# A change to a kernel

A Trainium2 kernel in raw Bass. Each change is traced through the code before it is run; then its result is given, and at the end why.

## The inputs

From the reference program:

~~~python
D_MODEL = 1024
BATCH = 1
SEQ = 512
DEPTH = 1
D_POOL = D_MODEL
POOL_GROUPS = 4
POOL_GROUP_DIM = D_POOL // POOL_GROUPS
POOL_WINDOWS = (2, 4, 8, 16)
D_MLSTM = D_MODEL
MLSTM_HEADS = 4
HEAD_DIM = D_MLSTM // MLSTM_HEADS
N_DIRS = 2
CONV_WIDTH = 5
CHUNK = 128
N_BRANCHES = 2
EPS = 1e-6
NEG_INIT = -1e30
SPLIT_SIZES = (D_POOL, D_POOL, D_MLSTM, D_MLSTM, D_MLSTM, D_MLSTM, D_MLSTM,
               2 * N_DIRS * MLSTM_HEADS, D_MODEL, D_MODEL)
D_IN = 2 * D_POOL + 5 * D_MLSTM + 2 * N_DIRS * MLSTM_HEADS + N_BRANCHES * D_MODEL
DEPTH_2 = 2
HEAD_DIM_2 = 64
A_Q_HEADS = 6
A_KV_HEADS = 2
WINDOW = 128
B_HEADS = 6
MOBA_BLOCK = 256
MOBA_TOPK = 3
MOBA_Q_CHUNK = 64
C_HEADS = 12
FOX_Q_BLOCK = 128
MEM_HEADS = 4
MEM_LEN = 256
EVEN_MIX = (A_Q_HEADS + B_HEADS + MEM_HEADS) * HEAD_DIM_2
ODD_MIX = (C_HEADS + MEM_HEADS) * HEAD_DIM_2
EVEN_IN = sum(EVEN_SPLIT)
ODD_IN = sum(ODD_SPLIT)
N_ALIBI = A_Q_HEADS + B_HEADS
NEG = -1e30
SCALE = HEAD_DIM_2 ** -0.5
def setup_inputs(seed=0):
    out = dict(first_inputs(seed))
    for name, value in second_inputs(seed + 1).items():
        if name != "x":
            out[name + "_2"] = value
    return out
def setup_inputs(seed=0):
    import zlib
    import numpy as np
    out = dict(_drawn_inputs(seed))
    spreads = {}
    factors = {'conv_qk_b': 8.0,
     'b_igate': 8.0,
     'e_norm_2': 8.0,
     'e_qk_norm_2': 8.0,
     'e_sinks_2': 5.937,
     'e_mem_norm_2': 8.0,
     'o_norm_2': 8.0,
     'o_qk_norm_2': 8.0,
     'o_mem_norm_2': 8.0}
    for name, (base, spread) in spreads.items():
        noise = np.random.default_rng([zlib.crc32(name.encode()), seed]).standard_normal(out[name].shape)
        drawn = base * np.exp(spread * noise) if base else spread * noise
        out[name] = __import__('jax').numpy.asarray(drawn.astype(out[name].dtype))
    for name, factor in factors.items():
        out[name] = (out[name] * factor).astype(out[name].dtype)
    return out
~~~

## The kernel

This version passes the check below. Parts that the changes do not touch are left out, as marked.

~~~python
from collections import namedtuple
from contextlib import ExitStack
import numpy as np
import concourse.bass as bass
from concourse import mybir
F32 = mybir.dt.float32
F32R = mybir.dt.float32r
BF16 = mybir.dt.bfloat16
ACT = mybir.ActivationFunctionType
ALU = mybir.AluOpType
AX = mybir.AxisListType
P = 128
D = 1024
KT = D // P
S = 512
TT = S // P
# ... lines 17 to 55 left out
Job = namedtuple("Job", "t k0 keys q k bias v sink slot")
# ... lines 57 to 92 left out
def hybrid_block_then_two_attention_layers(nc, A, vecs_d, consts_d, out):
    stack = ExitStack()
    with stack:
        base = (nc.sbuf_base + 63) // 64 * 64
        K = 1024
        def at(name, shape, offset, dt=F32):
            return nc.alloc_sbuf_tensor_at(name, shape, dt, offset=base + offset)
        def sem(name):
            return stack.enter_context(nc.semaphore(name))
# ... lines 102 to 105 left out
        op_hi = at("op_hi", [P, KT, S], OP, F32R)
        op_lo = at("op_lo", [P, KT, S], OP + 16 * K, F32R)
# ... lines 108 to 145 left out
        qk_hi = [[at(f"{n}_hi{h}", [P, 2, S], place, F32R) for n, place in zip("qk", pair)] for h, pair in enumerate(places)]
# ... lines 147 to 170 left out
        prT = [[at(f"prT{L}{i}", [P, S], place) for i, place in enumerate(places)] for L, places in enumerate((
# ... lines 172 to 178 left out
        acc = stack.enter_context(nc.psum_tensor("acc", [P, 4, S], F32))
# ... lines 180 to 256 left out
        nm_ready = sem("nm_ready")
        pr_ready = sem("pr_ready")
        prT_ready = sem("prT_ready")
        prT_copied = sem("prT_copied")
        ri_ready = sem("ri_ready")
        norm_ready = sem("norm_ready")
# ... lines 263 to 298 left out
        def wait_unit_done(eng, n):
            if n in FIRST_HALVES:
                eng.wait_ge(first_half_done, FIRST_HALVES[n])
            else:
                eng.wait_ge(acc_ready, UNIT_DONE[n])
        def wide_bank(a, t):
            return acc[:, 2 * ((a + t // 2) % 2) + t % 2, :]
        BY_POOL = {plan["gates"][0], plan["o_f"][0], plan["o_qk"][0]}
        for name in ("e_z", "e_out", "o_z", "o_out"):
            BY_POOL.update(range(plan[name][0], plan[name][0] + 4))
        GW = 64
        def splits(n):
            return sum((m in BY_POOL) == (n in BY_POOL) for m in range(n + 1))
        IN_HALVES = [plan["u"][0], plan["e_qk"][0]]
        def wait_first_half_split(eng, n):
            if n in IN_HALVES:
                eng.wait_ge(w_split_half, IN_HALVES.index(n) + 1)
            else:
                wait_split(eng, n)
        def wait_split(eng, n):
            eng.wait_ge(w_split_pool if n in BY_POOL else w_split, splits(n))
        def wview(w):
            return w.rearrange("(k p) n -> p k n", p=P)
        W1 = wview(A["w_in"][0])
        E_IN, O_IN = wview(A["e_w_in_2"][0]), wview(A["o_w_in_2"][0])
        raw3 = raw[:, :, :].rearrange("p s (k c) -> p s k c", k=KT)
        raw4 = raw[:, :, :].rearrange("p s (k c) -> p s k c", k=KT // 2)
        def heads_tiles(h):
            return slice(2 * h, 2 * h + 2), slice(KT + 2 * h, KT + 2 * h + 2)
        def piece(d, j):
            lo, hi = (P * j, S) if d == 0 else (0, P * (j + 1))
            return lo, hi, slice(PROB_AT[d, j], PROB_AT[d, j] + hi - lo)
        def tr_bank(k):
            return aux[:, k % 4, :]
        def first_bank(k):
            return acc[:, k, :] if k < 4 else aux[:, k - 4, :]
        FIRST_BANKS = [(plan[name + "_z"][1]) % 2 for name in "eo"]
        def logit_pair(L, p):
# ... lines 337 to 343 stand in the diff
        ROW_TILES = (0, 3, 1, 2)
        JOBS = [[], []]
        for j in range(A_HEADS // 2):
            for t in ROW_TILES:
                for kv in range(2):
                    h = j + kv * (A_HEADS // 2)
                    k0 = max(t - 1, 0)
                    JOBS[0].append(Job(t, k0, P * (t + 1 - k0), (j, HD2 * kv), (3, HD2 * kv),
                                       ("window", h, SLOPES[h]), HD2 * kv, h, kv))
        for j in range(B_HEADS // 2):
            for t in ROW_TILES:
                for e in range(2):
                    h = 2 * j + e
                    JOBS[0].append(Job(t, 0, P * (t + 1), (4 + j, HD2 * e), (7 + j, HD2 * e),
                                       ("dist", A_HEADS + h, SLOPES[A_HEADS + h]), P + HD2 * h, None, e))
        for j in range(C_HEADS // 2):
            for t in ROW_TILES:
                for e in range(2):
                    h = 2 * j + e
                    JOBS[1].append(Job(t, 0, P * (t + 1), (j, HD2 * e), (6 + j, HD2 * e), ("forget", h, 1.0),
                                       HD2 * h, None, h % 3))
        for L, q0 in enumerate((10, 12)):
            for j in range(M_HEADS // 2):
                for t in ROW_TILES:
                    for e in range(2):
                        h = 2 * j + e
                        JOBS[L].append(Job(t, 0, MEM, (q0 + j, HD2 * e), (j, HD2 * e), None,
                                           HD2 * h, None, e))
        assert len(JOBS[0]) == len(JOBS[1]) == 4 * 2 * KT
        PAIRS = [list(zip(jobs[0::2], jobs[1::2])) for jobs in JOBS]
        NP = len(PAIRS[0])
        NQ = NP // 2
        def z_due(i):
            return i // 2 - 1 if i >= 2 and i % 2 == 0 and i // 2 <= KT else None
        def out_due(i):
            return (i - 3) // 2 if i >= 3 and i % 2 and (i - 3) // 2 < KT else None
        def pr_slot(p, e):
            return 2 * (p % 3) + e
        @block.sync
        def _(sp):
# ... lines 384 to 503 left out
            def spread(h):
                if h >= 3:
                    last = max(i for i, job in enumerate(JOBS[1]) if job.bias is not None and job.bias[1] == h - 3)
                    sp.wait_ge(nm_ready, len(JOBS[0]) + last + 1)
# ... lines 508 to 582 left out
        def _(act):
# ... lines 584 to 614 left out
            def root(c):
                act.wait_ge(rssq_ready, seen["rssq"])
                nc.scalar.activation(small[:, c:c + 1], small[:, c:c + 1], ACT.Sqrt, scale=1.0 / D,
                                     bias=small[:, 14:15]).then_inc(rsd_ready, 1)
# ... lines 619 to 628 left out
            def evac(a, s, half, dst, func, **kw):
                act.wait_ge(acc_ready, a * 2 + 1 + half)
                ins = nc.scalar.activation(dst, acc[:, 2 * s + half:2 * s + half + 1, :], func, **kw)
                if half:
                    ins.then_inc(acc_free, 1)
            def stage(name, dst, func, bias=None):
                n0, a0, units = plan[name]
                act.wait_ge(acc_free, a0)
                for u in range(units):
                    for half in range(2):
                        j = u * 2 + half
                        kw = {} if bias is None else {"bias": V(bias[0], j + bias[1])}
# ... lines 641 to 645 left out
            for t in (0, 1, 3):
# ... lines 647 to 649 left out
                if t == 1:
                    act.wait_ge(xsq_by_vector, 1)
                    nc.scalar.activation(small[:, 2:3], small[:, 2:3], ACT.Sqrt, scale=1.0 / D,
                                         bias=small[:, 14:15]).then_inc(rsd_ready, 1)
# ... lines 654 to 656 left out
            def softplus_of_minus_abs(src, tmp):
                step(nc.scalar.activation(tmp, src, ACT.Abs))
                step(nc.scalar.activation(tmp, tmp, ACT.Exp, scale=-1.0))
                nc.scalar.activation(tmp, tmp, ACT.Ln, bias=1.0).then_inc(gate_exp, 1)
            n0, a0, units = plan["u"]
            act.wait_ge(acc_free, a0)
            for u in range(units):
# ... lines 664 to 669 left out
                if u:
                    for j in (2 * u - 2, 2 * u - 1):
                        head(win_t[:, j % 4, :], op_hi[:, j, :])
            for j in (2 * units - 2, 2 * units - 1):
                head(win_t[:, j % 4, :], op_hi[:, j, :])
            stage("za", zaT, ACT.Silu)
            n0, _, _ = plan["mix"]
            for j in range(KT):
                head(mixT[:, j, :], op_hi[:, j, :])
# ... lines 679 to 695 left out
            def qk_silu(u):
                for half in range(2):
                    j = u * 2 + half
                    act.wait_ge(conv_ready, j + 1)
                    nc.scalar.activation(qkT[:, j:j + 1, :], cacc[:, j % 4:j % 4 + 1, :], ACT.Silu,
                                         bias=V("conv_b", j)).then_inc(silu_ready, 1)
# ... lines 702 to 709 left out
            def rows_of_values(a, dst, cols, mid):
                for t in range(TT):
                    act.wait_ge(acc_ready, 2 * a + t + 1)
                    out_, src = dst[:, t, cols], wide_bank(a, t)
                    if dst is v_hi:
# ... lines 715 to 717 left out
                    if dst is v_hi:
# ... lines 719 to 747 left out
            for h in range(HEADS):
# ... lines 749 to 772 left out
                step(nc.scalar.activation(small[:, 4:8], small[:, 0:4], ACT.Ln, scale=1.0 / HD, bias=small[:, 14:15]))
# ... lines 774 to 778 left out
                for half in range(2):
                    act.wait_ge(acc_ready, 2 * a + 1 + half)
                    bank = acc[:, 2 * (a % 2) + half, :]
# ... lines 782 to 785 left out
            for j in range(KT):
                head(ogT[:, j, :], op_hi[:, j, :])
# ... lines 788 to 816 left out
            for t in range(TT):
# ... lines 818 to 820 left out
                nc.scalar.activation(small[:, 4 + t:5 + t], stats[:, 5, 2 * t + 1:2 * t + 2], ACT.Sqrt, scale=1.0 / D,
                                     bias=stats[:, 5, 2 * t:2 * t + 1]).then_inc(post_sd, 1)
# ... lines 823 to 827 left out
            def head_norm_squares(a, half, cols, ahead=0):
# ... lines 829 to 832 left out
                nc.scalar.activation(hn_sq[:, n % 2, 0:cols], acc[:, 2 * (a % 2) + half, 0:cols], ACT.Square).then_inc(sq_ready, 1)
            def head_norm_rsqrt(cols):
                n0 = seen["hn"]
                for n in (n0, n0 + 1):
# ... lines 837 to 839 left out
                    nc.scalar.activation(hn_rs[:, n % 2, 0:cols], aux[:, n % 2, 0:cols], ACT.Ln, scale=1.0 / HD2,
                                         bias=small[:, 14:15]).then_inc(ln_done, 1)
# ... lines 842 to 845 left out
            def value_rows(a, dst, tiles, u):
                act.wait_ge(acc_free, a)
                for half in range(2):
                    act.wait_ge(acc_ready, 2 * a + 1 + half)
                    src = acc[:, 2 * (a % 2) + half, :]
# ... lines 851 to 858 left out
            for L, name in enumerate("eo"):
# ... lines 860 to 880 left out
                        head_norm_squares(a0 + u, half, S, 2 if u else 0)
                    weight_heads(n0 + u + 2)
                    if u:
                        head_norm_rsqrt(S)
                    if L and u == 2:
                        act.wait_ge(gate_rows, 2)
                        softplus_of_minus_abs(frow[0:C_HEADS, 0, :], frow[0:C_HEADS, 1, :])
                n0, a0, units = plan[name + "_v"]
                weight_heads(n0 + 2)
                head_norm_rsqrt(S)
                rows_of_values(a0, vv, slice(0, WIDE), n0 + 3)
                if L:
                    value_rows(a0 + 2, vv, TT, 2)
                weight_heads(n0 + units + 1)
                az = plan[name + "_z"][1]
                pairs = PAIRS[L]
                def half_of_z(hu):
                    act.wait_ge(acc_ready, 2 * az + hu + 1)
                    if hu >= 2:
                        act.wait_ge(lo_ready, 32 + 8 * L + hu - 1)
                    nc.scalar.activation(zT[:, hu % 2, :], z_bank, ACT.Tanh, scale=0.5).then_inc(th_ready, 1)
                def probabilities_of(p):
                    for e, job in enumerate(pairs[p]):
                        i = 2 * p + e
                        act.wait_ge(nm_ready, 2 * pairs_done + i + 1)
                        tile = pr[:, pr_slot(p, e), 0:job.keys + (job.sink is not None)]
                        if job.bias is None and pairs_done + p >= 3:
                            act.wait_ge(prT_ready, pairs_done + p - 2)
                        nc.scalar.activation(tile, tile if job.bias is not None else logit_bank(L, p, e)[:, 0:job.keys], ACT.Exp,
                                             scale=-1.0, bias=stats[:, 1, i:i + 1],
                                             accum_out=stats[:, 2, i:i + 1]).then_inc(pr_ready, 1)
                def normalised(p):
                    act.wait_ge(ri_ready, pairs_done + p + 1)
                    for e, job in enumerate(pairs[p]):
                        tile = pr[:, pr_slot(p, e), 0:job.keys]
                        nc.scalar.activation(tile, tile, ACT.Copy,
                                             scale=stats[:, 4, 2 * p + e:2 * p + e + 1]).then_inc(norm_ready, 1)
# ... lines 918 to 927 stand in the diff
                        j = out_due(i)
                        head(zT[:, j % 2, :], op_hi[:, j, :])
                    if i < NQ:
                        normalised(2 * i)
                        probabilities_of(2 * i + 1)
                pairs_done += NP
                if L == 0:
                    squares(memrow, memn, MT, 20, lambda t: act.wait_ge(mem_in, 32))
                    heads_of_transposes("o_mem", memT[1][0], MEM, tiles=range(4))
                    weight_heads(plan["o_mem"][0])
                    heads_of_transposes("o_mem", memT[1][0], MEM, tiles=range(4, KT))
        @block.vector
        def _(dve):
            step = Steps(dve, dve_step)
            seen = {"rssq": 0, "rsd": 0, "tr": 0, "t": 0, "lo": 0, "hn": 0, "arg": 0, "unit": 0}
            v = nc.vector
            def weight_rests(upto):
                while seen["unit"] <= min(upto, UNITS - 1):
                    n = seen["unit"]
                    seen["unit"] += 1
                    if n in BY_POOL:
                        continue
                    slot = n % SLOTS
                    if n in IN_HALVES:
                        dve.wait_ge(w_hi_half, IN_HALVES.index(n) + 1)
                        half = slice(0, SLOT // 2)
                        v.tensor_tensor(wlo[:, slot, half], raw[:, slot, half], whi[:, slot, half].bitcast(F32),
                                        ALU.subtract).then_inc(w_split_half, 1)
                        if n == plan["e_qk"][0]:
                            return
                        weight_rest_second_half(n)
                        continue
                    dve.wait_ge(w_hi, splits(n))
                    v.tensor_tensor(wlo[:, slot, :], raw[:, slot, :], whi[:, slot, :].bitcast(F32),
                                    ALU.subtract).then_inc(w_split, 1)
            def weight_rest_second_half(n):
                slot, half = n % SLOTS, slice(SLOT // 2, SLOT)
# ... lines 965 to 1006 left out
            v.tensor_scalar(G(0), acc[0:64, 0, :], vecs[0:64, at_:at_ + 1], None, ALU.add)
            v.tensor_scalar(G(1), acc[64:128, 0, :], vecs[64:128, at_:at_ + 1], None, ALU.add).then_inc(acc_free, 1)
# ... lines 1009 to 1012 left out
            for g, w in enumerate(WINDOWS):
                dve.wait_ge(acc_free, a0 + g + 1)
                for j in (2 * g, 2 * g + 1):
# ... lines 1016 to 1033 left out
                    if j:
                        rest(win_t[:, (j - 1) % 4, :], op_hi[:, j - 1, :], op_lo[:, j - 1, :])
                    if j % 2 == 0:
                        weight_rests(n0 + g + 2)
            rest(win_t[:, (KT - 1) % 4, :], op_hi[:, KT - 1, :], op_lo[:, KT - 1, :])
# ... lines 1039 to 1063 left out
            for g in range(4):
                s = (a0 + g) % 2
                dve.wait_ge(acc_ready, 2 * (a0 + g + 1))
                for half in range(2):
                    j = 2 * g + half
                    tile_written(v.scalar_tensor_tensor(mixT[:, j, :], acc[:, 2 * s + half, :], V("pool_scale", j),
# ... lines 1070 to 1077 left out
            for j in range(KT):
                rest(mixT[:, j, :], op_hi[:, j, :], op_lo[:, j, :])
# ... lines 1080 to 1088 left out
            for u in range(units):
                for half in range(2):
                    dve.wait_ge(acc_ready, u * 2 + 2 * a0 + 1 + half)
                    m = mergedT[:, 2 * u + half, :]
                    ins = v.tensor_tensor(m, acc[:, 2 * ((a0 + u) % 2) + half, :], m, ALU.mult)
# ... lines 1094 to 1174 left out
            for h in range(HEADS):
# ... lines 1176 to 1201 left out
                for half in range(2):
                    dve.wait_ge(zb_ready, 2 * h + half + 1)
                    og = ogT[:, 2 * h + half, :]
                    ins = v.tensor_tensor(og, acc[:, 2 * (a % 2) + half, :], og, ALU.mult)
# ... lines 1206 to 1215 left out
            for j in range(KT):
                rest(ogT[:, j, :], op_hi[:, j, :], op_lo[:, j, :])
# ... lines 1218 to 1221 left out
            for u in range(units):
                for half in range(2):
                    j = 2 * u + half
                    dve.wait_ge(acc_ready, 2 * (a0 + u) + 1 + half)
                    ins = v.tensor_tensor(gbT[:, j, :], acc[:, 2 * ((a0 + u) % 2) + half, :], gbT[:, j, :], ALU.mult)
# ... lines 1227 to 1268 left out
            def head_norm_raw(a, half, dst, split_now=True):
# ... lines 1270 to 1272 left out
                ins = v.tensor_copy(dst, acc[:, 2 * (a % 2) + half, 0:dst.shape[-1]])
# ... lines 1274 to 1289 left out
            done = 0
            for L, name in enumerate("eo"):
# ... lines 1292 to 1304 left out
                if L:
# ... lines 1306 to 1309 left out
                    step(v.tensor_copy(R(0), acc[32:32 + C_HEADS, 2 * (a % 2), :]))
                    v.scalar_tensor_tensor(R(0), acc[0:C_HEADS, 2 * (a % 2), :], vecs[0:C_HEADS, VC["o_bf"]:VC["o_bf"] + 1],
# ... lines 1312 to 1341 left out
                pairs = PAIRS[L]
                az = plan[name + "_z"][1]
                def reciprocals(k):
                    dve.wait_ge(pr_ready, 2 * (done + k + 1))
                    i = 2 * k
                    v.reciprocal(stats[:, 4, i:i + 2], stats[:, 2, i:i + 2]).then_inc(ri_ready, 1)
                def biased(p, e):
                    job = pairs[p][e]
                    if done + p >= 3:
                        dve.wait_ge(prT_ready, done + p - 2)
                    dve.wait_ge(logit_ready, done + p + 1)
                    kind, h, slope = job.bias
                    least = stats[:, 1, 2 * p + e:2 * p + e + 1]
                    scale, start = 1.0, -FLOOR
                    if kind == "forget":
                        if job.t == 0:
                            dve.wait_ge(csum_in[job.slot], 16 * (h // 3 + 1))
                        bias = csum_all[:, job.slot, 0:job.keys]
                    else:
                        full = masks2[:, 0:S] if kind == "dist" else masks2[:, S + P:S + P + 2 * WIN]
                        bias = full[:, full.shape[-1] - job.keys:]
                        scale = slope
                    if job.sink is not None:
                        start = V("sinks", job.sink)
                        if e == 0:
                            at_ = VC["sinks"] + job.sink
                            v.tensor_copy(pr[:, pr_slot(p, 0):pr_slot(p, 0) + 2, job.keys],
                                          vecs[:, at_:at_ + A_HEADS // 2 + 1:A_HEADS // 2])
                    v.tensor_tensor_reduce(out=pr[:, pr_slot(p, e), 0:job.keys], in0=logit_bank(L, p, e)[:, 0:job.keys],
                                           in1=bias, scale=scale, scalar=start,
                                           op0=ALU.add, op1=ALU.min, accum_out=least).then_inc(nm_ready, 1)
                def least_of_pair(p):
                    dve.wait_ge(logit_ready, done + p + 1)
                    b = logit_pair(L, p)
                    v.tensor_reduce(stats[:, 1, 2 * p:2 * p + 2], acc[:, b:b + 2, 0:pairs[p][0].keys], AX.X,
                                    ALU.min).then_inc(nm_ready, 2)
                def turned(k):
                    dve.wait_ge(prT_ready, done + k + 1)
# ... lines 1380 to 1386 stand in the diff
                    tile = zT[:, hu % 2, :]
                    ins = v.scalar_tensor_tensor(tile, tile, 1.0, z_bank, ALU.add, ALU.mult)
                    if hu % 2 == 0:
                        ins.then_inc(z_half, 1)
                    else:
                        if hu == 1:
                            dve.wait_ge(acc_free, az)
                        ins.then_inc(acc_free, 1)
                def gated_out(j):
                    dve.wait_ge(o_ready, done + TT * (j + 1))
                    if j % 2:
                        dve.wait_ge(acc_free, az + j // 2 + 1)
                    else:
                        dve.wait_ge(z_half, 4 * L + j // 2 + 1)
                    tile_written(v.scalar_tensor_tensor(zT[:, j % 2, :], out_bank, 0.5, zT[:, j % 2, :],
                                                        ALU.mult, ALU.mult))
                for i in range(NQ + 2):
                    A, B = 2 * i, 2 * i + 1
                    if 2 <= i:
# ... lines 1406 to 1419 stand in the diff
                        turned(A - 2)
                    if i < NQ:
                        reciprocals(A)
                    if i < NQ:
                        if pairs[B][0].bias is None:
                            least_of_pair(B)
                        else:
                            for e in range(2):
                                biased(B, e)
                    if out_due(i) is not None:
                        j = out_due(i)
                        rest(zT[:, j % 2, :], op_hi[:, j, :], op_lo[:, j, :])
                done += NP
                if L == 0:
                    normalise(memrow, memn, MT, 20)
                _, a0, _ = plan[name + "_out"]
                def residual(c, t):
                    a = a0 + 2 * c
                    dve.wait_ge(acc_ready, 2 * a + t + 1)
                    rows = xrow[:, t, WIDE * c:WIDE * c + WIDE]
                    ins = v.tensor_tensor(rows, wide_bank(a, t), rows, ALU.add)
                    if t % 2:
                        ins.then_inc(acc_free, 1)
                    elif c and L == 0:
                        ins.then_inc(x_rows, 1)
                    elif c and t == 2:
                        ins.then_inc(last_rows, 1)
                    if t % 2 and c and L == 0:
                        dve.wait_ge(acc_free, a + t // 2 + 1)
                        dve.sem_inc(x_rows, 1)
                for t in range(TT):
                    residual(0, t)
                if L == 0:
                    rests_of_transposes("o_mem", *memT[1], MEM, tiles=range(4))
                    weight_rests(plan["o_mem"][0])
                    rests_of_transposes("o_mem", *memT[1], MEM, tiles=range(4, KT))
                for t in range(TT):
                    residual(1, t)
# ... lines 1458 to 1464 left out
        def _(pe):
            seen = {"xn": 0, "tr": 0, "hn": 0}
            mm = nc.tensor.matmul
            def product(out_, w_hi_, w_lo_, x_hi, x_lo, first, last):
                mm(out_, w_hi_, x_hi, start=first, stop=False)
                mm(out_, w_hi_, x_lo, start=False, stop=False)
                return mm(out_, w_lo_, x_hi, start=False, stop=last)
# ... lines 1472 to 1475 left out
            def by_channels(n, a, s, b, x_hi, x_lo, cols=S):
                unit_waits(n, a)
                for half in range(2):
                    channel_half(s, b, half, x_hi, x_lo, cols, None, n)
            def channel_half(s, b, half, x_hi, x_lo, cols=S, tiles_split=None, n=None):
                for k in range(KT):
                    if tiles_split is not None and half == 0:
                        next_tile(tiles_split, k)
                    if half == 0 and k == KT // 2 and n in IN_HALVES:
                        wait_split(pe, n)
                    c = k * UC + half * P
                    ins = product(acc[:, 2 * b + half, 0:cols], whi[:, s, c:c + P], wlo[:, s, c:c + P],
                                  x_hi[:, k, :], x_lo[:, k, :], k == 0, k == KT - 1)
                ins.then_inc(acc_ready, 1)
            def by_rows(n, a, s, b, x_hi, x_lo, tiles=TT):
                unit_waits(n, a)
                per = tiles // 2
                for t in range(tiles):
                    out_ = acc[:, 2 * b + t // per, UC * (t % per):UC * (t % per) + UC]
                    for k in range(KT):
                        ins = product(out_, x_hi[:, k, P * t:P * t + P], x_lo[:, k, P * t:P * t + P],
                                      whi[:, s, k * UC:k * UC + UC], wlo[:, s, k * UC:k * UC + UC], k == 0, k == KT - 1)
                    if t % per == per - 1:
                        ins.then_inc(acc_ready, 1)
            def wide_product(n, a, t, k, x_hi, x_lo):
                s, c = n % SLOTS, WIDE * (k % 4)
                return product(wide_bank(a, t), x_hi[:, k, P * t:P * t + P], x_lo[:, k, P * t:P * t + P],
                               whi[:, s, c:c + WIDE], wlo[:, s, c:c + WIDE], k == 0, k == KT - 1)
            def wide_rows(n, a, x_hi, x_lo, between=None):
                for kh in range(2):
                    wait_split(pe, n + kh)
                    for t in range(TT):
                        if kh == 0 and t % 2 == 0:
                            pe.wait_ge(acc_free, a + t // 2 - 1)
                        for k in range(4 * kh, 4 * kh + 4):
                            ins = wide_product(n + kh, a, t, k, x_hi, x_lo)
                        if kh:
                            ins.then_inc(acc_ready, 1)
                    if kh == 0:
# ... lines 1515 to 1521 stand in the diff
                    pe.wait_ge(lo_ready, rests_before + k + 1)
# ... lines 1523 to 1528 stand in the diff
                    if k == 3:
                        ins.then_inc(first_half_done, 1)
            def rows_stage(name, x_hi, x_lo, rests_before, with_memory, first=0):
                n0, a0, units = plan[name]
                rows_as_tiles_come(n0, a0, x_hi, x_lo, rests_before, range(first, KT))
                if with_memory:
                    memory_transposes(range(4))
                wide_rows(n0 + 2, a0 + 2, x_hi, x_lo, (lambda: memory_transposes(range(4, KT))) if with_memory else None)
            def stage(name, kind, x_hi, x_lo):
                n0, a0, units = plan[name]
                for u in range(units):
                    kind(n0 + u, a0 + u, (n0 + u) % SLOTS, (a0 + u) % 2, x_hi, x_lo)
            def row_transpose(t, k):
                return nc.tensor.transpose(aux[:, k % 4, P * t:P * t + P], xnrow[:, t, P * k:P * k + P], ident[:])
            def next_tile(before, k):
                if 1 <= k and k + 3 < KT:
                    for t in range(TT):
                        ins = row_transpose(t, k + 3)
                    ins.then_inc(tr_ready, 1)
                pe.wait_ge(tr_lo, before + k + 1)
            def memory_transposes(tiles):
                if tiles[0] == 0:
                    seen["xn"] += MT
                    pe.wait_ge(xn_ready, seen["xn"])
                for k in tiles:
                    pe.wait_ge(tr_lo, seen["tr"] - 3)
                    for t in range(MT):
                        ins = nc.tensor.transpose(aux[:, k % 4, P * t:P * t + P], memn[:, t, P * k:P * k + P], ident[:])
                    ins.then_inc(tr_ready, 1)
                    seen["tr"] += 1
            pe.wait_ge(ident_in, 16)
            for n in range(WARM):
                nc.tensor.transpose(first_bank(0)[:, 0:P], ident[:], ident[:])
            for t in range(TT):
                seen["xn"] += 1
                pe.wait_ge(xn_ready, seen["xn"])
                for k in range(KT):
# ... lines 1566 to 1570 left out
            for k in range(KT):
                pe.wait_ge(tr_lo, k + 1)
                ins = product(acc[:, 0, :], whi[:, 0, P * k:P * k + P], wlo[:, 0, P * k:P * k + P],
# ... lines 1574 to 1579 left out
            for g in range(4):
                unit_waits(n, a0 + g)
                for m in range(2):
                    for kk in range(2):
                        c = (2 * g + kk) * UC + P * m
                        ins = product(acc[:, 2 * ((a0 + g) % 2) + m, :], whi[:, n % SLOTS, c:c + P], wlo[:, n % SLOTS, c:c + P],
                                      op_hi[:, 2 * g + kk, :], op_lo[:, 2 * g + kk, :], kk == 0, kk == 1)
# ... lines 1587 to 1593 left out
            stage("pa", by_channels, op_hi, op_lo)
# ... lines 1595 to 1604 left out
            def score_tiles(h, tiles):
                pe.wait_ge(qk_split, 2 * (h + 1))
                (q_hi, k_hi), (q_lo, k_lo) = qk_hi[h], (qk_lo[:, tiles_, :] for tiles_ in heads_tiles(h))
                for j in tiles:
                    keys = slice(P * j, P * j + P)
                    if j >= 2:
                        pe.wait_ge(p_ready, TT * h + j - 1)
                    for kk in range(2):
                        ins = product(aux[:, 2 + j % 2, :], k_hi[:, kk, keys], k_lo[:, kk, keys],
                                      q_hi[:, kk, :], q_lo[:, kk, :], kk == 0, kk == 1)
                    ins.then_inc(s_ready, 1)
            def values(h):
# ... lines 1617 to 1619 left out
                for t in range(TT):
                    if t >= 2:
                        pe.wait_ge(hb_ready, TT * h + t - 1)
                    for d in range(2):
                        keys = range(0, t + 1) if d == 0 else range(t, TT)
                        for j in keys:
# ... lines 1626 to 1630 left out
                            mm(out_, p_hi, values_hi, start=j == keys[0], stop=False)
                            mm(out_[:, 0:HD], p_hi, v_lo[h][:, j, :], start=False, stop=False)
                            ins = mm(out_, prob_lo[:, at_:at_ + P], values_hi, start=False, stop=j == keys[-1])
# ... lines 1634 to 1668 left out
            stage("pb", by_channels, op_hi, op_lo)
# ... lines 1670 to 1678 left out
            done = 0
            for L, name in enumerate("eo"):
# ... lines 1681 to 1696 left out
                for t in range(MT):
                    if t:
                        first_transposes(range(TT))
                    for k in range(KT):
                        c = k * UC
                        ins = product(acc[:, 2 * (a % 2) + t, 0:UC], memT[L][0][:, k, P * t:P * t + P],
# ... lines 1703 to 1707 left out
                if L:
# ... lines 1709 to 1711 left out
                    def first_product(k):
# ... lines 1713 to 1717 left out
                        ins = product(acc[:, 2 * (a0 % 2), :], whi[:, n0 % SLOTS, c:c + P], wlo[:, n0 % SLOTS, c:c + P],
# ... lines 1719 to 1721 left out
                    for k in range(KT):
                        next_tile(split_before, k)
                        w = whi[:, n % SLOTS, GW * k:GW * k + GW]
                        mm(acc[0:GW, 2 * (a % 2), :], w, ht_hi[:, k, :], start=k == 0, stop=False)
                        ins = mm(acc[0:GW, 2 * (a % 2), :], w, ht_lo[:, k, :], start=False, stop=k == KT - 1)
# ... lines 1727 to 1749 left out
                    sum_squares(S)
                    sum_squares(S)
                wide_rows(n0, a0, ht_hi, ht_lo, last_norms)
                if L:
                    by_rows(n0 + 2, a0 + 2, (n0 + 2) % SLOTS, (a0 + 2) % 2, ht_hi, ht_lo)
                def z_product(i):
                    u, half, k = i // (2 * KT), i // KT % 2, i % KT
                    n0, a0, _ = plan[name + "_z"]
                    n, a = n0 + u, a0 + u
                    if k == 0 and half == 0:
                        wait_split(pe, n)
                        if u:
                            pe.wait_ge(acc_free, a)
                    if k == 0 and half:
                        pe.wait_ge(z_half, 4 * L + u + 1)
                    c = k * UC + half * P
                    ins = product(z_bank, whi[:, n % SLOTS, c:c + P], wlo[:, n % SLOTS, c:c + P],
                                  ht_hi[:, k, :], ht_lo[:, k, :], k == 0, k == KT - 1)
                    if k == KT - 1:
                        ins.then_inc(acc_ready, 1)
                pairs = PAIRS[L]
                n_out, a_out, _ = plan[name + "_out"]
                pe.wait_ge(acc_free, plan[name + "_z"][1] - 1)
                pe.wait_ge(hn_done, seen["hn"])
                def logits(p):
                    first = pairs[p][0]
                    forget = first.bias is not None and first.bias[0] == "forget"
                    ends = [c for c in range(2 * P, first.keys, 2 * P)] + [first.keys]
                    if forget and first.keys - P not in [0] + ends:
                        ends.insert(-1, first.keys - P)
                    c = 0
                    for end in ends:
                        for e, job in enumerate(pairs[p]):
                            (qt, qp), (kt_, kp) = job.q, job.k
                            k0 = P * job.k0
                            ins = mm(logit_bank(L, p, e)[:, c:end], qk[qp:qp + HD2, qt, P * job.t:P * job.t + P],
                                     (mkT if job.bias is None else qk)[kp:kp + HD2, kt_, k0 + c:k0 + end],
                                     start=not forget, stop=not forget or end == first.keys)
                        c = end
                    ins.then_inc(logit_ready, 1)
                def causal(p):
                    if p == 1:
                        pe.wait_ge(acc_free, plan[name + "_z"][1])
                    if p >= 2:
                        pe.wait_ge(nm_ready if pairs[p - 2][0].bias is not None else pr_ready, 2 * (done + p - 1))
                    for e, job in enumerate(pairs[p]):
# ... lines 1796 to 1807 stand in the diff
                    pe.wait_ge(prT_copied, done + k + 1)
                    job = pairs[k][0]
                    j, nb = k // TT, job.keys // P
                    if job.t == 0 and (L or j):
                        pe.wait_ge(t_ready, 32 + 8 * L + j)
                    for b in range(nb):
                        for e, one in enumerate(pairs[k]):
                            ins = mm(out_bank[HD2 * e:HD2 * e + HD2, P * job.t:P * job.t + P],
                                     (mv if job.bias is None else vv)[:, job.k0 + b, one.v:one.v + HD2],
                                     prT[L][2 * (k % 2) + e][:, P * b:P * b + P], start=b == 0, stop=b == nb - 1)
                    ins.then_inc(o_ready, 1)
                for i in range(NQ + 2):
                    if 0 < i < NQ:
                        causal(2 * i)
                        causal(2 * i + 1)
                        logits(2 * i)
                        logits(2 * i + 1)
                    elif i == 0:
                        causal(0)
                        logits(0)
                        causal(1)
                        logits(1)
                    if i >= 2:
                        weighted(2 * i - 4)
# ... lines 1832 to 1851 stand in the diff
    return np.ascontiguousarray(np.reshape(v, (-1, P)).T)
def pack(inputs):
    vecs = np.zeros((P, NVEC), np.float32)
    def put(name, block, rows=slice(None)):
        vecs[rows, VC[name]:VC[name] + block.shape[1]] = block
    put("pre_g", columns(inputs["norm_pre_g"][0]))
    put("conv_w", inputs["conv_qk_w"][0].reshape(TAPS, 16, P).transpose(2, 1, 0).reshape(P, 16 * TAPS))
    put("conv_b", columns(inputs["conv_qk_b"][0]))
    put("pool_scale", columns(inputs["pool_scale"][0]))
    put("mlstm_g", columns(inputs["mlstm_norm_g"][0]))
    put("b_merge", columns(inputs["b_merge"][0]))
    put("e_norm", columns(inputs["e_norm_2"][0]))
    put("e_mem", columns(inputs["e_mem_norm_2"][0]))
    put("o_norm", columns(inputs["o_norm_2"][0]))
    put("o_mem", columns(inputs["o_mem_norm_2"][0]))
    for half in range(2):
        put("e_qk", inputs["e_qk_norm_2"][0].T, slice(HD2 * half, HD2 * half + HD2))
        put("o_qk", inputs["o_qk_norm_2"][0].T, slice(HD2 * half, HD2 * half + HD2))
        put("b_if", inputs["b_igate"][0, half][:, None], slice(32 * half, 32 * half + HEADS))
        put("b_if", inputs["b_fgate"][0, half][:, None], slice(64 + 32 * half, 64 + 32 * half + HEADS))
    put("sinks", np.broadcast_to(inputs["e_sinks_2"][0][None, :], (P, A_HEADS)))
    put("o_bf", inputs["o_b_f_2"][0][:, None], slice(0, C_HEADS))
    put("sloped", inverse_slopes())
    put("edge", np.broadcast_to(edge_constants()[None, :], (P, 2 * PAD * len(WINDOWS))))
    return vecs
DIRECT = ["x", "w_in", "pool_mix_w", "w_proj_pool", "w_proj_mlstm", "w_out", "norm_post_g", "mem_2",
          "e_w_in_2", "e_w_mem_kv_2", "e_w_out_2", "o_w_in_2", "o_w_mem_kv_2", "o_w_out_2"]
def kernel(**inputs):
    import concourse.bacc as bacc
    from concourse.bass_utils import run_bass_kernel_spmd
    nc = bacc.Bacc("TRN2", target_bir_lowering=False, num_devices=1)
    inputs = {k: np.asarray(v) for k, v in inputs.items()}
    arrays = {k: np.ascontiguousarray(inputs[k]) for k in DIRECT}
    arrays["vecs"] = pack(inputs)
    arrays["consts"] = shape_constants()
    aps = {k: nc.dram_tensor(k + "_dram", a.shape, F32, kind="ExternalInput").ap() for k, a in arrays.items()}
    out = nc.dram_tensor("out_dram", (1, S, D), F32, kind="ExternalOutput").ap()
    hybrid_block_then_two_attention_layers(nc, aps, aps["vecs"], aps["consts"], out)
    result = run_bass_kernel_spmd(nc, [{k + "_dram": a for k, a in arrays.items()}], core_ids=[0])
    return result.results[0]["out_dram"]
~~~

## The check

Each version is built for the chip and then run in the instruction-level simulator with its race detector on. The run must end, and the outputs must be finite and agree with the reference within bounds. A version can fail by a data race, a semaphore race, a deadlock, NaN or inf, wrong values, a read of memory that it has not written, or a refusal by the build. The simulator fills memory that was never written with NaN and refuses most reads of bytes that still belong to an earlier tile. The race detector takes semaphore waits and drains, with what follows from them, as order. Queue order serves between TensorE's matmuls and transposes, except in the row-tile case below; on another engine it does not order a compute instruction's write after an earlier compute instruction's read, whatever the distance. It also counts as data races, when nothing orders them, two engines on one PSUM bank and 32-partition quadrant, reads included; two matmuls from different row tiles of one tiling mode into one bank and quadrant; and two Pool instructions in which different Q7 cores both read or both write the same 16 partitions, the cores being counted from each operand's start partition. A wait on an engine's compute instruction covers its earlier compute instructions. Most reads of SBUF or PSUM bytes last written under another tensor's name are refused, padding included.

## Change 1, to the kernel above

~~~diff
--- before.py
+++ after.py
@@ -337,7 +337,11 @@
             return 2 * ((FIRST_BANKS[L] + p) % 2)
         def logit_bank(L, p, e):
             return acc[:, logit_pair(L, p) + e, :]
-        def trans_bank(e):
+        HALF = S // 2
+        def trans_bank(L, k, e):
+            if k % 2 == 0:
+                pair = logit_pair(L, 0 if k < NP - 2 else 1)
+                return acc[:, pair + e, HALF:S]
             return aux[:, e, :]
         z_bank = aux[:, 2, :]
         out_bank = aux[:, 3, :]
@@ -918,10 +922,10 @@
                 for i in range(NQ + 2):
                     if L == 0 and i == 13:
                         act.dma_start(memrow[:], memv).then_inc(mem_in, 16)
+                    if 1 <= i <= NQ:
+                        normalised(2 * i - 1)
                     if z_due(i) is not None:
                         half_of_z(z_due(i))
-                    if 1 <= i <= NQ:
-                        normalised(2 * i - 1)
                     if i < NQ:
                         probabilities_of(2 * i)
                     if out_due(i) is not None:
@@ -1380,7 +1384,7 @@
                     if done + k >= 2:
                         dve.wait_ge(o_ready, done + k - 1)
                     for e, job in enumerate(pairs[k]):
-                        ins = v.tensor_copy(prT[L][2 * (k % 2) + e][:, 0:job.keys], trans_bank(e)[:, 0:job.keys])
+                        ins = v.tensor_copy(prT[L][2 * (k % 2) + e][:, 0:job.keys], trans_bank(L, k, e)[:, 0:job.keys])
                     ins.then_inc(prT_copied, 1)
                 def gate(hu):
                     dve.wait_ge(th_ready, 8 * L + hu + 1)
@@ -1406,14 +1410,14 @@
                         turned(A - 3)
                     if 1 <= i <= NQ:
                         reciprocals(A - 1)
-                    if z_due(i) is not None:
-                        gate(z_due(i))
                     if i < NQ:
                         if pairs[A][0].bias is None:
                             least_of_pair(A)
                         else:
                             for e in range(2):
                                 biased(A, e)
+                    if z_due(i) is not None:
+                        gate(z_due(i))
                     if out_due(i) is not None:
                         gated_out(out_due(i))
                     if 1 <= i <= NQ:
@@ -1515,7 +1519,7 @@
                         ins.then_inc(first_half_done, 1)
                         if between is not None:
                             between()
-            def rows_as_tiles_come(n, a, x_hi, x_lo, rests_before, tiles):
+            def rows_as_tiles_come(n, a, x_hi, x_lo, rests_before, tiles, last_bank=None):
                 for k in tiles:
                     if k % 4 == 0:
                         wait_split(pe, n + k // 4)
@@ -1523,6 +1527,8 @@
                     for t in range(TT):
                         if k == 0 and t % 2 == 0:
                             pe.wait_ge(acc_free, a + t // 2 - 1)
+                        if k == 0 and t == TT // 2 and last_bank is not None:
+                            last_bank()
                         ins = wide_product(n + k // 4, a, t, k, x_hi, x_lo)
                         if k == KT - 1:
                             ins.then_inc(acc_ready, 1)
@@ -1796,12 +1802,12 @@
                         if job.bias is not None and job.bias[0] == "forget":
                             mm(logit_bank(L, p, e)[:, job.keys - P:job.keys], ident_b[:], causal_b[:], start=True, stop=False)
                 def turn(k):
-                    if done + k:
-                        pe.wait_ge(prT_copied, done + k)
+                    if done + k >= 2:
+                        pe.wait_ge(prT_copied, done + k - 1)
                     for e, job in enumerate(pairs[k]):
                         pe.wait_ge(norm_ready, 2 * (done + k) + e + 1)
                         for b in range(job.keys // P):
-                            ins = nc.tensor.transpose(trans_bank(e)[:, P * b:P * b + P],
+                            ins = nc.tensor.transpose(trans_bank(L, k, e)[:, P * b:P * b + P],
                                                       pr[:, pr_slot(k, e), P * b:P * b + P], ident[:])
                     ins.then_inc(prT_ready, 1)
                 def weighted(k):
@@ -1832,20 +1838,15 @@
                         weighted(2 * i - 3)
                     if 1 <= i <= NQ:
                         turn(2 * i - 2)
+                        turn(2 * i - 1)
                     if i < NQ:
-                        z_product(4 * i)
-                        z_product(4 * i + 1)
+                        for n in range(4):
+                            z_product(4 * i + n)
                     if i == NQ:
                         pe.wait_ge(acc_free, a_out)
                         pe.wait_ge(pr_ready, 2 * (done + NP))
-                        rows_as_tiles_come(n_out, a_out, op_hi, op_lo, 32 + 8 * L, range(0, 2))
-                    if 1 <= i <= NQ:
-                        turn(2 * i - 1)
-                    if i < NQ:
-                        z_product(4 * i + 2)
-                        z_product(4 * i + 3)
-                    if i == NQ:
-                        rows_as_tiles_come(n_out, a_out, op_hi, op_lo, 32 + 8 * L, range(2, 3))
+                        rows_as_tiles_come(n_out, a_out, op_hi, op_lo, 32 + 8 * L, range(0, 3),
+                                           lambda: pe.wait_ge(prT_copied, done + NP - 1))
                 done += NP
                 rows_stage(name + "_out", op_hi, op_lo, 32 + 8 * L, L == 0, 3)
 def columns(v):
~~~

### Trace

1. The hunks, in order.
- `trans_bank(L, k, e)`: an even pair k now transposes into `acc[:, pair + e, 256:512]`, with `pair = logit_pair(L, 0)` for k < NP-2 and `logit_pair(L, 1)` for k = NP-2. An odd k keeps `aux[:, e, :]`.
- ScalarE loop: `normalised(2i-1)` moves ahead of `half_of_z`. It touches `ri_ready`, `norm_ready`, `th_ready`.
- `turned(k)`: the VectorE copy reads the new `trans_bank`.
- VectorE loop: `gate` moves behind `biased(A, e)` / `least_of_pair(A)`.
- `rows_as_tiles_come`: a `last_bank` hook runs at k = 0, t = 2.
- `turn(k)`: the wait drops from `prT_copied >= done + k` to `done + k - 1`, and the destination is the new bank.
- TensorE loop: `turn(2i-2)` and `turn(2i-1)` are adjacent, four `z_product` calls follow, and at i = NQ three k-tiles run with the hook `prT_copied >= done + NP - 1`.

2. Sizes. There are 64 jobs per layer, so NP = 32 and NQ = 16. `acc` is `[P, 4, 512]` fp32, so each `acc[:, b, :]` is 2 KiB per partition. The Trainium skill, "PSUM — Partial Sum Buffer", gives 2 KiB as the size of one bank. Columns 0:256 and 256:512 of `acc[:, b, :]` therefore lie in one bank.

3. Does the half bank hold an even pair's keys? `ROW_TILES = (0, 3, 1, 2)` gives t = 0 for k%4 = 0 and t = 1 for k%4 = 2.
- Window heads: t = 0 gives 128 keys; t = 1 has k0 = 0 and 256 keys.
- Distance and forget heads: 128 and 256.
- Memory heads: `MEM`, which follows MEM_LEN = 256; its line is left out.
The slices `[:, P*b:P*b+P]` and `[:, 0:job.keys]` stay within 256 columns. The 512- and 384-key pairs are odd and go to `aux`. A TensorE transpose into PSUM and a VectorE read from PSUM are legal, and `turned(k)` waits on `prT_ready >= done + k + 1`, so the copy reads bytes already written under the name `acc`.

4. Is the weaker wait in `turn` enough for reuse of the transpose area? `turned(k)` raises `prT_copied` to done + k + 1. `turn(k)` waits for done + k - 1, which is `turned(k-2)`, the last reader of the same-parity area. For k = 3 the count is 2, `turned(1)`, the reader of `aux[:, e]`. For k = 4 it is 3, `turned(2)`. That reuse is ordered.

5. Which banks do even transposes share with the logits? `logit_pair(L, p) = 2 * ((FIRST_BANKS[L] + p) % 2)` depends only on the parity of p. With c = `logit_pair(L, 0)`, every even p has its logits in banks c and c+1, columns 0:keys, and every even k < 30 transposes into banks c and c+1, columns 256 up. The bytes are disjoint and the bank is the same, on all 128 partitions.

6. Is `turn(0)` ordered against the reader of `logits(2)`? Layer 0, trip i = 1, done = 0.
TensorE issues `causal(2)`, `causal(3)`, `logits(2)`, `logits(3)`, `turn(0)`, `turn(1)`. Its waits up to `turn(0)`:
- `causal(2)`: `nm_ready >= 2`, which is `biased(0, 1)`.
- `causal(3)`: `nm_ready >= 4`, which is `biased(1, 1)`.
- `turn(0)`: no `prT_copied` wait, since done + k < 2; `norm_ready >= 1` and `>= 2`, which is `normalised(0)` of ScalarE trip 0.
All of these come from trip 0 of the other engines. `turn(0)` then writes `acc[:, c + e, 256:384]`.
VectorE in trip 1 runs `reciprocals(1)` and then `biased(2, 0)`, whose `tensor_tensor_reduce` reads `logit_bank(L, 2, 0)[:, 0:256]`, bank c. Its waits:
- `reciprocals(1)`: `pr_ready >= 4`, ScalarE trip 0.
- `if done + p >= 3` is false for p = 2, so there is no `prT_ready` wait.
- `logit_ready >= 3`, raised by the last matmul of `logits(2)`, which precedes `turn(0)`.
No wait of `turn(0)` reaches `nm_ready >= 5`, and no wait of `biased(2, 0)` reaches `prT_ready >= 1`. A TensorE write and a VectorE read meet on bank c, all four quadrants, unordered. The same PSUM page states that a different address within one bank and quadrant still collides, and the check counts two engines on one bank and quadrant as a data race.

7. Does a later trip gain an edge? Take i = 5: `turn(8)` against `biased(10, e)`.
- `weighted(7)` waits `prT_copied >= 8`, `turned(7)`, the first item of VectorE trip 5, ahead of `biased(10)`.
- `weighted(6)` has t = 1 and no `t_ready` wait. Where that wait applies, as in `weighted(4)` at i = 4, it names `gated_out(0)` of trip 3.
- `turn(8)` waits `prT_copied >= 7` and `norm_ready >= 17`, ScalarE trip 4.
- `biased(10)` waits `prT_ready >= 8`, which is `turn(7)`, not `turn(8)`.
The pair is again unordered, so the conflict recurs on each trip. For the memory pairs `least_of_pair(A)` and the `Exp` in `probabilities_of(2i)` read the same banks with equally early waits.

8. Do later logits overwrite the bank while `turned(2i-2)` reads it? In layer 0, `logits(2i+2)` follows `causal(2i+3)`, which waits for `biased(2i+1, 1)` (for a memory pair, for the `Exp` in `probabilities_of(2i+1)`, which waited for `least_of_pair(2i+1)`), placed after `turned(A - 2)` on VectorE; a wait on a compute instruction covers the engine's earlier compute instructions, so this closes. In layer 1 the forget matmul in `causal(2i+2)` writes bank c after only `nm_ready >= 2*(done + 2i + 1)`, `biased(2i, 1)`, which precedes `turned(2i-2)`. That is a second bank conflict, met later.

9. Last trip with a `turn`, i = 16. `turn(30)` writes the odd banks, where `logits(31)` stand. `weighted(29)` waits for `turned(29)`, which covers `least_of_pair(31)`. ScalarE's `probabilities_of(31)` reads those banks after `normalised(30)`, and `turn(30)` waits only `norm_ready >= 2*(done+30) + e + 1`. The `pr_ready >= 2*(done+NP)` wait comes after both turns. A third open pair. The hook's count, done + 31, is `turned(30)` and is reachable; which banks t = 2, 3 take depends on `plan`, which is left out.

10. Can the reordering deadlock? `turn(2i-1)` needs `normalised(2i-1)`, now first in ScalarE trip i. That needs `reciprocals(A-1)`, behind `turned(A-3)`, which needs `turn(2i-3)` of the previous trip. `half_of_z(hu)` at i = 2hu + 2 needs z products 8hu to 8hu+7 from trips i-2 and i-1. `z_product` at k = 0 in trip 2hu waits for `gate(hu-1)` of VectorE trip 2hu, behind `biased(A)`, which needs only `logits(A)` and `turn(A-3)`. Every wait points to an instruction issued earlier, so no cycle forms. Increment counts are unchanged.

11. Accumulation bits. The forget group of `causal(p)` and `logits(p)` is issued whole before `turn(2i-2)` on TensorE, so a transpose does not fall inside the open group.

12. Weighing. Shapes, operands and counts hold, and no cycle was found. The first fault met is step 6: `turn(0)` writes bank c while `biased(2, 0)` reads it in layer 0, trip 1, with no semaphore path either way on any schedule. Steps 7, 8 and 9 follow behind it. The forecast is a PSUM bank conflict reported as a data race.

Verdict before the run: it fails with a data race (chance of passing: 3 in 100).

### Result

The version failed with a data race.

~~~text
PsumBankConflict: PSUM bank conflict (core 0): DVE READ(acc) and the earlier PE WRITE(acc) both use PSUM bank 2, partitions 0-31, and nothing orders them: the earlier instruction is PE instruction #3365 and engine DVE is only synchronized with PE instructions through #3362.
Prior Instruction I-8310 :  PE Matmult wait:S[norm_ready]>=1 out=[dt.float32@acc_set+1280:[[2048, 128], [1, 128]]] in=[dt.float32@ident_56_set:[[128, 128], [1, 128]], dt.float32@pr_131_set:[[3072, 128], [1, 128]]] start_tensor_calc=True stop_tensor_calc=True is_transpose=True tile_size=(128, 128) tile_position=(0, 0) 
Current Instruction I-3586 : DVE TENSOR_TENSOR_REDUCE_ADD_MIN out=[dt.float32@pr_131_set+2048:[[3072, 128], [1, 256]], dt.float32@stats_68_set+68:[[384, 128], [1, 1]]] in=[dt.float32@acc_set+1024:[[2048, 128], [1, 256]], dt.float32@masks2_60_set+640:[[896, 128], [1, 256]], dt.float32@vecs_58_set+179:[[256, 128], [1, 1]], 0.6299605249474366] isa_opcode=174 verify=True op_name=TENSOR_TENSOR_REDUCE_ADD_MIN rd1_en=True subdim=0 shape=CustomDveShape.TTSS imm2=0.0 row=2 perf_max=0 stateful=False 
~~~

## Trying a fix

Step 6 found it: DVE's `biased(2, 0)` read meets PE instruction #3365, the `turn(0)` write, in PSUM bank 2, with DVE synchronized only through #3362. Steps 7 to 9 name recurrences. Repair needs reader-before-`turn` waits and, for step 8, `turned` before `causal` reuses the bank.

~~~diff
--- before.py
+++ after.py
@@ -1799,4 +1799,6 @@
                     if p >= 2:
                         pe.wait_ge(nm_ready if pairs[p - 2][0].bias is not None else pr_ready, 2 * (done + p - 1))
+                    if p >= 4 and p % 2 == 0:
+                        pe.wait_ge(prT_copied, done + p - 3)
                     for e, job in enumerate(pairs[p]):
                         if job.bias is not None and job.bias[0] == "forget":
@@ -1805,4 +1807,7 @@
                     if done + k >= 2:
                         pe.wait_ge(prT_copied, done + k - 1)
+                    if k % 2 == 0:
+                        p = min(k + 2, NP - 1)
+                        pe.wait_ge(nm_ready if pairs[p][0].bias is not None else pr_ready, 2 * (done + p + 1))
                     for e, job in enumerate(pairs[k]):
                         pe.wait_ge(norm_ready, 2 * (done + k) + e + 1)
~~~

Each even `turn` now follows the last read of the logits in its bank: `biased` through `nm_ready`, memory `Exp` through `pr_ready`. `causal(p)` waits for `turned(p - 4)`. All awaited work depends only on earlier TensorE instructions, so no cycle appears, and counts stay as they are. The remaining risk is the trip i = 16, where the banks of the output product likely match the hook but rest on the left-out `plan`. A pass is likely. Chance of passing: 88 in 100.

The patched version passed the check.

The run confirms that the readers' waits and the `prT_copied` wait close the conflicts without a deadlock; no run tested either hunk alone, and the patched version was not run on a chip. The patch cures the fault. It gives up the overlap of an even `turn(k)`, and the work queued behind it, with the reads of the bank's current logits. For pairs without the forget matmul, the wait in `causal` repeats an order that already held; step 8 traced it for layer 0 only.

## Why change 1 failed

The rule comes from the Trainium skill, "PSUM — Partial Sum Buffer": two engines on one bank and quadrant collide even at disjoint columns. Before the change `trans_bank` returned `aux[:, e, :]`, away from the logits, so `turn` needed no wait for their readers.

A chip is harmed when the two overlap: `PSUM_COLLISION`, status 1004, wrong reads (not run).

The trace in hindsight. The forecast was right. Step 6 decided it and named the reported pair; c is 2.

Step 9, "`turn(30)` waits only `norm_ready`": it also waits `prT_copied >= done + 29`, `turned(28)`, which does not cover `probabilities_of(31)`, so the finding stands. Step 10, "needs only `logits(A)` and `turn(A-3)`": forget jobs with t = 0 also wait `csum_in`.

Step 3 (`MEM` = 256), step 7 (`t_ready` naming `gated_out(0)`) and step 9 (`plan`) rested on left-out lines. The further conflicts of steps 7, 8 and 9 were not reported; the patched version orders each of them and passes. It keeps the hook and the half-bank slices, so the check found no fault in those either.

To carry over. When a change moves a TensorE output into the unused columns of a PSUM tensor, compute its bank and list every other engine's access to that bank in the same trip, the next trip and the last. Each such pair that shares a 32-partition quadrant needs an order by semaphore waits or drains, direct or through other instructions, because disjoint columns within one bank and quadrant do not separate them.
